# A change to a kernel

A Trainium2 kernel in Tile. Each change is traced through the code before it is run; then its result is given, and at the end why.

## The inputs

From the reference program:

~~~python
D_MODEL = 1024
BATCH = 1
SEQ = 1024
DEPTH = 2
GRID_W = 64
CTX_LEN = 256
N_MIXERS = 2
N_Q_HEADS = 16
N_KV_HEADS = 4
HEAD_DIM = 128
ATTN_WIDTH = N_Q_HEADS * HEAD_DIM
KV_WIDTH = N_KV_HEADS * HEAD_DIM
ATTN_PROJ = 2 * ATTN_WIDTH + 2 * KV_WIDTH
WINDOW = 128
BLOCK = 128
ROPE_BASE = 10000.0
CONV_WIDTH = 2 * D_MODEL
CONV_PROJ = 3 * CONV_WIDTH
CONV_K = 31
EPS = 1e-6
kernel_name = "hybrid_swa_sink_conformer_prefix_dit"
_drawn_inputs = setup_inputs
def setup_inputs(seed: int = 0) -> dict:
    key = jax.random.key(seed)
    ks = jax.random.split(key, 20)
    n_attn = (DEPTH + N_MIXERS - 1) // N_MIXERS
    n_conv = DEPTH // N_MIXERS
    nrm = jax.random.normal
    f32 = jnp.float32
    return {
        "x": nrm(ks[0], (BATCH, SEQ, D_MODEL), f32),
        "c": nrm(ks[1], (BATCH, D_MODEL), f32),
        "ctx": nrm(ks[2], (BATCH, CTX_LEN, D_MODEL), f32),
        "c_ctx": nrm(ks[3], (D_MODEL,), f32),
        "ada_w": nrm(ks[4], (DEPTH, D_MODEL, 3 * D_MODEL), f32) * D_MODEL ** -0.5,
        "ada_b": nrm(ks[5], (DEPTH, 3 * D_MODEL), f32) * 0.01,
        "norm_g": 1.0 + 0.01 * nrm(ks[6], (DEPTH, D_MODEL), f32),
        "attn_w_in": nrm(ks[7], (n_attn, D_MODEL, ATTN_PROJ), f32) * D_MODEL ** -0.5,
        "attn_sink": nrm(ks[8], (n_attn, N_Q_HEADS), f32) * 0.5,
        "attn_w_out": nrm(ks[9], (n_attn, ATTN_WIDTH, D_MODEL), f32) * ATTN_WIDTH ** -0.5,
        "conv_w_in": nrm(ks[10], (n_conv, D_MODEL, CONV_PROJ), f32) * D_MODEL ** -0.5,
        "conv_b_in": nrm(ks[11], (n_conv, CONV_PROJ), f32) * 0.01,
        "conv_dw_w": nrm(ks[12], (n_conv, CONV_K, CONV_WIDTH), f32) * CONV_K ** -0.5,
        "conv_dw_b": nrm(ks[13], (n_conv, CONV_WIDTH), f32) * 0.01,
        "conv_ln_g": 1.0 + 0.01 * nrm(ks[14], (n_conv, CONV_WIDTH), f32),
        "conv_ln_b": nrm(ks[15], (n_conv, CONV_WIDTH), f32) * 0.01,
        "conv_w_out": nrm(ks[16], (n_conv, CONV_WIDTH, D_MODEL), f32) * CONV_WIDTH ** -0.5,
        "final_g": 1.0 + 0.01 * nrm(ks[17], (D_MODEL,), f32),
    }
def setup_inputs(seed=0):
    import zlib
    import numpy as np
    out = dict(_drawn_inputs(seed))
    spreads = {}
    factors = {'ada_b': 5.506,
     'norm_g': 8.0,
     'attn_sink': 8.0,
     'conv_b_in': 54.106,
     'conv_dw_b': 64.0,
     'conv_ln_g': 64.0,
     'conv_ln_b': 64.0,
     'final_g': 31.974}
    for name, (base, spread) in spreads.items():
        noise = np.random.default_rng([zlib.crc32(name.encode()), seed]).standard_normal(out[name].shape)
        drawn = base * np.exp(spread * noise) if base else spread * noise
        out[name] = __import__('jax').numpy.asarray(drawn.astype(out[name].dtype))
    for name, factor in factors.items():
        out[name] = (out[name] * factor).astype(out[name].dtype)
    return out
~~~

## The kernel

This version passes the check below. Parts that the changes do not touch are left out, as marked.

~~~python
from contextlib import ExitStack
from collections import deque
import numpy as np
import concourse.bass as bass
import concourse.tile as tile
from concourse import mybir
from concourse._compat import with_exitstack
F32 = mybir.dt.float32
F32R = mybir.dt.float32r
AF = mybir.ActivationFunctionType
ALU = mybir.AluOpType
P = 128
D = 1024
T = 1024
CT = 256
KT = D // P
NH = 16
NG = 4
HD = 128
AW = NH * HD
KW = NG * HD
CW = 2 * D
NJ = CW // P
TAPS = 31
EPS = 1e-6
SCALE = HD ** -0.5
NEG = -1.0e30
TB = T // P
ADA_FP = ((0, 0),)
FILL = 12
DEFER = 6
EARLY = 2
FIRST = 5
EARLY_ROWS = 7
EARLY_FROM = 3
KEEP = 8
BYBLOCK = 3
ZV = (1, 4, 7)
P_COST = 1.5
D_COST = 0.75
JSPLIT = 15
ZFROM = 8
EA = 2
LOWS = 5
LATE_FROM = 7
LN_AT = (1, 6, 7)
LN1_AT = ((0, 2), (1, 0), (1, 1))
class Pages:
    def __init__(self, pool, n, tag, words):
        self.pool, self.tag, self.words = pool, tag, words
        self.free_ = deque(range(n))
        self.at = {}
        self.count = 0
    def alloc(self, dt, shape=None, name="pg"):
        if not self.free_:
            raise RuntimeError(str([t[1].name for t in self.at.values()]))
        i = self.free_.popleft()
        self.count += 1
        t = self.pool.tile([P] + list(shape or [self.words]), dt, tag=f"{self.tag}{i}",
                           name=f"{name}_{self.tag}_{self.count}", bufs=1)
        self.at[id(t)] = (i, t)
        return t
    def free(self, *ts):
        for t in ts:
            i, _ = self.at.pop(id(t))
            self.free_.append(i)
class InOrder:
    def __init__(self, tc, eng):
        self.tc, self.eng, self.on = tc, eng, False
    def __getattr__(self, name):
        f = getattr(self.eng, name)
        def call(*a, **k):
            r = f(*a, **k)
            return self.tc.keep_in_program_order(r) if self.on else r
        return call
@with_exitstack
def backbone_kernel(
    ctx_stack: ExitStack,
    tc: tile.TileContext,
    x, c, ctx, c_ctx, ada_w, ada_b, norm_g, attn_w_in, attn_sink, attn_w_out,
    conv_w_in, conv_b_in, conv_dw_w, conv_dw_b, conv_ln_g, conv_ln_b, conv_w_out, final_g,
    k_cos, k_sin, k_mask, k_ident, k_sel,
    out,
):
    nc = tc.nc
    V, A, G, PE, SY = (InOrder(tc, e) for e in (nc.vector, nc.scalar, nc.gpsimd, nc.tensor, nc.sync))
    def pin(which):
        for k, e in zip("VAGPS", (V, A, G, PE, SY)):
            e.on = k in which
    PSUM = bass.MemoryType.PSUM
    cpool = ctx_stack.enter_context(tc.tile_pool(name="cpool", bufs=1))
    pgpool = ctx_stack.enter_context(tc.tile_pool(name="pages", bufs=1))
    ps = ctx_stack.enter_context(tc.tile_pool(name="ps", bufs=2, space=PSUM))
    dr = ctx_stack.enter_context(tc.tile_pool(name="dr", bufs=1, space=bass.MemoryType.DRAM))
    pg = Pages(pgpool, 45, "page", 1024)
    hp = Pages(pgpool, 6, "half", 528)
    uid = [0]
    def nm(s):
        uid[0] += 1
        return f"{s}_{uid[0]}"
    def ps_s():
        return ps.tile([P, 1024], F32, tag="s", name=nm("pss"), bufs=2)
    oflip = [0]
    def ps_o(i=None):
        if i is None:
            oflip[0] ^= 1
            i = oflip[0]
        return ps.tile([P, 512], F32, tag=f"o{i}", name=nm("pso"), bufs=1)
    def ps_g():
        return ps.tile([P, 512], F32, tag="g", name=nm("psg"), bufs=2)
    flip = [0]
    def ps_og():
        flip[0] ^= 1
        return ps_o() if flip[0] else ps_g()
    def ctile(shape, dt, name):
        return cpool.tile(shape, dt, tag=name, name=name, bufs=1)
    def small(shape, dt=F32, name="sm", bufs=2):
        return cpool.tile(shape, dt, tag=f"{name}", name=nm(name), bufs=bufs)
    def act(out, in_, func, **kw):
        return A.activation(out=out, in_=in_, func=func, **kw)
    def tt(eng, out, a, b, op):
        return eng.tensor_tensor(out=out, in0=a, in1=b, op=op)
    def stt(out, in0, scalar, in1, op0, op1):
        return V.scalar_tensor_tensor(out=out, in0=in0, scalar=scalar, in1=in1, op0=op0, op1=op1)
    def split_lo(eng, lo, full, hi):
        return tt(eng, lo, full, hi.bitcast(F32), ALU.subtract)
    ident = ctile([P, P], F32, "ident")
    vt = ctile([P, P], F32, "vt")
    sel = ctile([P, 2], F32, "sel")
    sink = ctile([P, NH], F32, "sink")
    nsink = ctile([P, NH], F32, "nsink")
    ones = ctile([P, P], F32, "ones")
    dww = ctile([P, NJ, TAPS], F32, "dww")
# ... lines 134 to 142 left out
    def rstd_of(ssum, n, width):
        ms = small([P, width], name=f"ms{width}")
        V.tensor_scalar(out=ms, in0=ssum, scalar1=1.0 / n, scalar2=EPS, op0=ALU.mult, op1=ALU.add)
        sq = small([P, width], name=f"sq{width}")
        act(sq, ms, AF.Sqrt)
        r = small([P, width], name=f"rr{width}")
        V.reciprocal(r, sq)
        q = small([P, width], name=f"rq{width}")
        tt(V, q, r, r, ALU.mult)
        tt(V, q, q, ms, ALU.mult)
        V.tensor_scalar(out=q, in0=q, scalar1=-0.5, scalar2=1.5, op0=ALU.mult, op1=ALU.add)
        r2 = small([P, width], name=f"r2{width}")
        tt(V, r2, r, q, ALU.mult)
        return r2
    def mm3(o, wh, wl, rh, rl, start, stop):
        PE.matmul(o, wh, rh, start=start, stop=False)
        PE.matmul(o, wh, rl, start=False, stop=False)
        PE.matmul(o, wl, rh, start=False, stop=stop)
    class WStream:
        def __init__(self, srcs, nraw=2, lo_eng=None, hp=False):
            self.hp = hp
            self.srcs = srcs
            self.raw, self.hl = {}, {}
            self.nl = self.ns = 0
            self.nraw = nraw
            self.lo_eng = lo_eng or (lambda i: V)
        def load(self):
            if self.nl >= len(self.srcs) or self.nl - self.ns >= self.nraw:
                return
            i = self.nl
            r = pg.alloc(F32, [KT, P], "wraw")
            SY.dma_start(out=r, in_=self.srcs[i].rearrange("(k p) n -> p k n", p=P))
            self.raw[i] = r
            self.nl += 1
        def split(self):
            if self.ns >= self.nl:
                return
            i = self.ns
            r = self.raw.pop(i)
            h, l = pg.alloc(F32R, [KT, P], "whi"), pg.alloc(F32R, [KT, P], "wlo")
            if self.hp:
                with tc.high_priority():
                    act(h, r, AF.Copy)
                    split_lo(self.lo_eng(i), l, r, h)
            else:
                act(h, r, AF.Copy)
                split_lo(self.lo_eng(i), l, r, h)
            pg.free(r)
            self.hl[i] = (h, l)
            self.ns += 1
        def need(self, i):
            while self.ns <= i:
                self.load()
                self.split()
            return self.hl[i]
        def done(self, i):
            pg.free(*self.hl.pop(i))
    W = attn_w_in[0]
    def wcol(c0):
        return W[:, c0:c0 + P]
    wk = [wcol(AW + g * P) for g in range(NG)]
    wv = [wcol(AW + KW + g * P) for g in range(NG)]
    chunks = []
    cidx = {}
    def add_chunk(key, src):
        cidx[key] = len(chunks)
        chunks.append(src)
    for key, src in (("k", 0), wk[0]), (("q", 0), wcol(0)), (("v", 0), wv[0]):
        add_chunk(key, src)
    for h in range(NH):
        add_chunk(("z", h), wcol(AW + 2 * KW + h * P))
        if h + 1 < NH:
            add_chunk(("q", h + 1), wcol((h + 1) * P))
        if h % 4 == 3 and h + 1 < NH:
            add_chunk(("k", h // 4 + 1), wk[h // 4 + 1])
            add_chunk(("v", h // 4 + 1), wv[h // 4 + 1])
    wsA = WStream(chunks, nraw=4, lo_eng=lambda i: V if i in (2, 3) else G)
    NPR = KT // 2
    R = {}
    araw = {}
    def ada_load(pr):
        R[pr] = hp.alloc(F32, None, "arow")
        araw[pr] = [pg.alloc(F32, [2, 2, 256], "araw") for _ in range(4)]
        for i in range(4):
            for j in range(2):
                SY.dma_start(out=araw[pr][i][:, :, j],
                             in_=ada_w[0, i * 256:i * 256 + 256, j * D + pr * 256:j * D + pr * 256 + 256]
                             .rearrange("(k p) n -> p k n", p=P))
        for j in range(2):
            SY.dma_start(out=R[pr][4:5, j * 256:j * 256 + 256], in_=ada_b[0:1, j * D + pr * 256:j * D + pr * 256 + 256])
    def load_rows(src, n):
        ts = [pg.alloc(F32, [1024], "x") for _ in range(n)]
        for i in range(n):
            SY.dma_start(out=ts[i], in_=src[i * P:(i + 1) * P, :])
        return ts
    SY.dma_start(out=sel, in_=k_sel)
    xs0 = load_rows(x[0, 0:512], 4)
    ada_load(0)
    wsA.load()
    wsA.load()
    ada_load(1)
    wsA.load()
    ada_load(2)
    cx = load_rows(ctx[0], 2)
    cs = ctile([P, 16], F32, "cs")
    tp = ps_g()
    PE.transpose(tp[:, 0:32], crow, ident[0:32, 0:32])
    act(cs, tp[:, 0:16], AF.Silu)
    V.tensor_copy(vt[:, 96:112], tp[:, 16:32])
    hp.free(crow_pg)
    c4 = ctile([P, KT, 4], F32R, "c4")
    csv = cs.rearrange("p (r k) -> p k r", r=2)
    V.tensor_copy(c4[:, :, 0:2], csv)
    tt(V, c4[:, :, 2:4], csv, c4[:, :, 0:2].bitcast(F32), ALU.subtract)
    def sumsq(tok, acc):
        junk = pg.alloc(F32, [1024], "junk")
        act(junk, tok, AF.Square, accum_out=acc)
        pg.free(junk)
    def normalise(ts, engs):
        n = len(ts)
        ss = small([P, n], name=f"ssx{n}", bufs=2)
        for i in range(n):
            sumsq(ts[i], ss[:, i:i + 1])
        r = rstd_of(ss, D, n)
        for i in range(n):
            engs[i].tensor_scalar(out=ts[i], in0=ts[i], scalar1=r[:, i:i + 1], scalar2=1.0, op0=ALU.mult, op1=ALU.mult)
    mods = [ctile([P, 4, 2], F32, f"mod{pr}") for pr in range(NPR)]
    Hh, Hl = [], []
    Hc = []
    cf = ctile([P, KT, 4], F32, "cf")
    G.memset(cf[:, :, 2:4], 0.0)
    V.tensor_copy(cf[:, :, 0:2], csv)
    def modulated(psrc, dsts, s, b, n, lo_eng):
        f = pg.alloc(F32, [1024], "hf")
        V.tensor_scalar(out=f[:, 0:n], in0=psrc, scalar1=s, scalar2=b, op0=ALU.mult, op1=ALU.add)
        for dh, dl, view in dsts:
            act(dh, view(f), AF.Copy)
            split_lo(lo_eng, dl, view(f), dh)
        pg.free(f)
    def ada_split(pr):
        for i in range(4):
            if (pr, i) not in ADA_FP:
                raw = araw[pr][i]
                rv = raw.rearrange("p a b c -> p a (b c)")
                h, l = pg.alloc(F32R, [2, 512], "ahi"), pg.alloc(F32R, [2, 512], "alo")
                act(h, rv, AF.Copy)
                split_lo(V, l, rv, h)
                pg.free(raw)
                araw[pr][i] = (h, l)
# ... lines 292 to 305 left out
    def ada_cols(pr):
        rw, m = R.pop(pr), mods[pr]
        cps = ps_o(1)
        for i in range(4):
            PE.matmul(cps[:, 2 * i:2 * i + 2], rw[0:5, i * P:(i + 1) * P], sel[0:5], start=True, stop=True)
        hp.free(rw)
        with tc.high_priority():
            V.tensor_copy(m[:, 0:2], cps[:, 0:4].rearrange("p (a b) -> p a b", b=2))
            for i in range(2):
                V.tensor_scalar(out=m[:, 2 + i], in0=cps[:, 4 + 2 * i:6 + 2 * i], scalar1=1.0,
                                scalar2=vt[:, 96 + 2 * pr + i:97 + 2 * pr + i], op0=ALU.add, op1=ALU.mult)
    def turn(ts, kt, bank):
        tp = bank()
        for i in range(len(ts)):
            PE.transpose(tp[:, i * P:(i + 1) * P], ts[i][:, kt * P:(kt + 1) * P], ident)
        return tp
    def x_tile(tp, kt, half, eng):
        if half == 0:
            Hh.append(pg.alloc(F32R, [1024], "hh"))
            Hl.append(pg.alloc(F32R, [1024], "hl"))
        sl = slice(half * 512, half * 512 + 512)
        m, i = mods[kt // 2], kt % 2
        with tc.high_priority():
            modulated(tp, [(Hh[kt][:, sl], Hl[kt][:, sl], lambda f: f[:, 0:512])], m[:, 2 + i, 0:1], m[:, i, 0:1], 512, eng)
    def c_tile(kt, bank=1):
        m, i = mods[kt // 2], kt % 2
        if kt % 4 == 0:
            Hc.append((pg.alloc(F32R, [4, CT], "hch"), pg.alloc(F32R, [4, CT], "hcl")))
        h, l = (t[:, kt % 4] for t in Hc[kt // 4])
        modulated(turn(cx, kt, lambda: ps_o(bank))[:, 0:CT], [(h, l, lambda f: f[:, 0:CT])],
                  m[:, 2 + i, 1:2], m[:, i, 1:2], CT, V)
        if kt == KT - 1:
            pg.free(*cx)
    def x_mm(kt, half, acc, which):
        sl = slice(half * 512, half * 512 + 512)
        for n in which:
            w = wsA.hl[n]
            mm3(acc[n], w[0][:, kt], w[1][:, kt], Hh[kt][:, sl], Hl[kt][:, sl], kt == 0, kt == KT - 1)
# ... lines 344 to 391 left out
    def vt_split(vf, n, dh, dl):
        tp = ps_o()
        for i in range(n // P):
            PE.transpose(tp[:, i * P:(i + 1) * P], vf[:, i * P:(i + 1) * P], ident)
        t3 = tp[:, 0:n].rearrange("p (a b) -> p a b", b=P)
        act(dh, t3, AF.Copy)
        split_lo(V, dl, t3, dh)
# ... lines 399 to 410 left out
    ozd = dr.tile([NH, P, T], F32, tag="ozd", name="ozd")
# ... lines 412 to 421 left out
    def turn_vecs():
        tp = ps_o()
        PE.transpose(tp[:, 0:96], vecs[0:96], ident[0:96, 0:96])
        V.tensor_copy(vt[:, 0:96], tp[:, 0:96])
        hp.free(vecs_pg)
        tp = ps_o()
        PE.transpose(tp[:, 0:32], abrow[0:32], ident[0:32, 0:32])
        V.tensor_copy(abt, tp[:, 0:32])
        hp.free(ab_pg)
    abt = ctile([P, 32], F32, "abt")
    gd = [dr.tile([1, D], F32, tag=f"gd{i}", name=f"gd{i}") for i in range(2)]
    mod1 = ctile([P, 16], F32, "mod1")
    acc_a = mask_pg[:, 768:1024]
    ada_raw = [cpool.tile([P, n], F32, tag=t, name=t + "_raw", bufs=1)[:, 0:256]
# ... lines 436 to 438 left out
    def after(ins, anchor=anchor):
        if anchor:
            tc.add_manual_dep(ins.ins, anchor[0].ins.name, mybir.DependencyInfo(
                mybir.DependencyClass.NoSync, mybir.DependencyReason.DATA), reason="behind the softmax")
    def ada_rest():
        todo = [(l, c0) for l, c0 in [(0, 2048 + 256 * i) for i in range(4)] + [(1, 256 * i) for i in range(12)]]
        todo = [(l, c0, kt) for l, c0 in todo for kt in range(KT)]
        def load(i):
            l, c0, kt = todo[i]
            SY.dma_start(out=ada_raw[i % 2], in_=ada_w[l, kt * P:(kt + 1) * P, c0:c0 + 256])
        load(0)
        for i, (l, c0, kt) in enumerate(todo):
# ... lines 451 to 453 left out
            if kt == 0:
                after(V.tensor_scalar(out=acc_a, in0=raw, scalar1=cs[:, kt:kt + 1], scalar2=None, op0=ALU.mult))
                for b in range(2):
                    col = (c0 - 2048 if l == 0 else 1024 + c0) // P + b
                    bs = slice(b * P, b * P + P)
                    stt(acc_a[:, bs], ident, abt[:, col:col + 1], acc_a[:, bs], ALU.mult, ALU.add)
            else:
                after(stt(acc_a, raw, cs[:, kt:kt + 1], acc_a, ALU.mult, ALU.add))
            yield
            if kt < KT - 1:
# ... lines 464 to 477 left out
    NK = NJ // 2
    wolA, wolC = (dr.tile([2, NK, P, 2, 512], F32, tag=n, name=n) for n in ("wolA", "wolC"))
    def pair_rows(ap, m, kk):
        return ap[kk * 256:kk * 256 + 256, m * 512:m * 512 + 512].rearrange("(a p) n -> p a n", p=P)
    def low_parts():
        items = [(pair_rows(w, m, kk), d[m, kk]) for w, d in ((Wo, wolA), (Wp, wolC)) for m in range(2) for kk in range(NK)]
        for src, dst in items:
            raw = pg.alloc(F32, [2, 512], "low")
            SY.dma_start(out=raw, in_=src)
            yield "open"
            for b in range(2):
# ... lines 489 to 500 left out
    def proj_attn():
        st, oz = {}, {}
        todo = {"load": 0, "split": 0}
        def load(i):
            s, kk = seqB[i]
            h, m = subs[s]
            w, wl = pg.alloc(F32, [2, 512], "wo"), pg.alloc(F32R, [2, 512], "wol")
            SY.dma_start(out=w, in_=pair_rows(Wo, m, kk))
            SY.dma_start(out=wl.bitcast(F32), in_=wolA[m, kk])
            st[i] = [w, wl]
            if m == 0:
                f = pg.alloc(F32, [2, 512], "ozf")
                SY.dma_start(out=f, in_=ozd[2 * kk:2 * kk + 2, :, h * 512:h * 512 + 512].rearrange("a p n -> p a n"))
                oz[(h, kk)] = f
        def split(i):
            s, kk = seqB[i]
            h, m = subs[s]
            w, wl = st[i]
            wh = pg.alloc(F32R, [2, 512], "woh")
            act(wh, w, AF.Copy)
            pg.free(w)
            st[i] = (wh, wl)
            if m == 0:
                f = oz[(h, kk)]
                oh, ol = pg.alloc(F32R, [2, 512], "ozh"), pg.alloc(F32R, [2, 512], "ozl")
                act(oh, f, AF.Copy)
                split_lo(V, ol, f, oh)
                pg.free(f)
                oz[(h, kk)] = (oh, ol)
        def ahead(i, nl, ns):
            while todo["load"] <= min(i + nl, len(seqB) - 1):
                load(todo["load"])
                todo["load"] += 1
            while todo["split"] <= min(i + ns, len(seqB) - 1):
                split(todo["split"])
                todo["split"] += 1
        def block(s, kk, b, acc, w, o):
            for e in range(2):
                lh, ll = (t[:, e, b * P:b * P + P] for t in o)
                for a, c in ((lh, w[0]), (lh, w[1]), (ll, w[0])):
                    PE.matmul(acc, a, c[:, e], start=kk == 0 and e == 0 and a is lh and c is w[0],
                              stop=kk == NK - 1 and e == 1 and a is ll)
                    yield
        for i in range(EA):
            ahead(i, 0, -1)
            yield
        ahead(0, 1, 0)
        yield
        banks = {4: ps_g(), 5: ps_g()}
        for i in range(EARLY_ROWS):
            ahead(i, EA, min(1, EARLY_ROWS - 1 - i))
            for b in range(2):
                yield from block(0, i, b, banks[4 + b], st[i], oz[(0, i)])
# ... lines 554 to 559 left out
        for i, (s, kk) in enumerate(seqB):
            h, m = subs[s]
            acc = [banks[b] for b in ((4, 5, 0, 1), (2, 3, 4, 5), (0, 1, 4, 5), (2, 0, 3, 1))[s]]
            ahead(i, EA, 0)
            if kk == 4:
                xr = [pg.alloc(F32, [2, 512], "xr") for _ in range(2)]
# ... lines 566 to 569 left out
            if i >= len(seqB) - BYBLOCK:
                ahead(i, EA, 1)
                held.append((kk, w, o))
                bgA(s, kk)
# ... lines 574 to 581 left out
            for b in range(2 if i < EARLY_ROWS else 0, 4):
                run(block(s, kk, b, acc[b], w, o))
                if b == 2:
                    ahead(i, EA, 1)
            pg.free(*w)
            if m:
# ... lines 588 to 593 left out
    def evac0(s, b, acc, xr):
# ... lines 595 to 602 left out
        tt(V, t, acc, gbc0[0][:, ns], ALU.mult)
        tt(G if b % 2 and s < len(subs) - 1 else V, t, t, xr[b // 2][:, b % 2], ALU.add)
        if b % 2:
            pg.free(xr[b // 2])
# ... lines 607 to 610 left out
        if m == 0:
            return
        tt(V, ss[:, 0:1], ss[:, 0:1], ss[:, 1:2], ALU.add)
        r = rstd_of(ss[:, 0:1], D, 1)
        for m in range(2):
# ... lines 616 to 625 left out
    def turn_in(h, kt):
# ... lines 627 to 635 left out
        with tc.high_priority():
            modulated(tp, [(H2h[(h, kt)], H2l[(h, kt)], lambda f: f[:, 0:512].rearrange("p (n a) -> p a n", a=2))],
                      mod1[:, 8 + kt:9 + kt], mod1[:, kt:kt + 1], 512, V if h or kt % 2 == 0 else G)
        if kt % 4 == 3:
            pg.free(*(x1.pop(("n", kt // 4, i)) for i in range(2)))
    x1d = dr.tile([T, D], F32, tag="x1d", name="x1d")
# ... lines 642 to 644 left out
    def early_proj():
        pg.free(*Hh, *Hl, cos, sin)
        for v in projA:
            if v == "early":
                break
            yield
# ... lines 651 to 653 left out
    def gemm_half(wc, half, o):
        wh, wl = wc
        sl = slice(half * 512, half * 512 + 512)
        for kt in range(KT):
            PE.matmul(o, wh[:, kt], Hh[kt][:, sl], start=kt == 0, stop=False)
            yield
            PE.matmul(o, wh[:, kt], Hl[kt][:, sl], start=False, stop=False)
            yield
            PE.matmul(o, wl[:, kt], Hh[kt][:, sl], start=False, stop=kt == KT - 1)
            yield
    def rope(o, sl, dh, dl, eng):
        qe, qs, m = (hp.alloc(F32, None, "rope") for _ in range(3))
        e, w, r = qe[:, 0:512], qs[:, 0:512], m[:, 0:512]
        act(e, o, AF.Copy)
        A.dma_start(out=w[0:64], in_=e[64:128])
        A.dma_start(out=w[64:128], in_=e[0:64])
        tt(V, r, o, cos[:, sl], ALU.mult)
        tt(G, w, w, sin[:, sl], ALU.mult)
        tt(eng, r, r, w, ALU.add)
        act(dh, r, AF.Copy)
        split_lo(G, dl, r, dh)
        hp.free(qe, qs, m)
    vlate = {}
    def finish(kind, n, half, o, d):
        sl = slice(half * 512, half * 512 + 512)
        if kind in "kv" and half == 2:
            c = kvt[n][2]
            if kind == "k":
                act(c[:, 0], o[:, 0:CT], AF.Copy)
                split_lo(V, c[:, 1], o[:, 0:CT], c[:, 0])
                return None
        if kind in "qk":
            return rope(o, sl, d[0][:, sl], d[1][:, sl], G if kind == "q" and n else V)
        if kind == "z":
            act(d[:, sl], o, AF.Tanh, scale=0.5)
            stt(d[:, sl], d[:, sl], 1.0, o, ALU.add, ALU.mult)
            return None
        w = CT if half == 2 else 512
        f = hp.alloc(F32, None, "vf")
        act(f[:, 0:w], o[:, 0:w], AF.Copy)
        def tail():
            if half == 2:
                vt_split(f, CT, *(c[:, i].rearrange("p (a b) -> p a b", b=P) for i in (2, 3)))
            else:
                vt_split(f, 512, *(t[:, half * 4:half * 4 + 4] for t in d))
            hp.free(f)
        return tail
    def target(kind, n):
        if kind == "q":
            qt[n] = d = (pg.alloc(F32R, [1024], "qh"), pg.alloc(F32R, [1024], "ql"))
        elif kind == "k":
            kvt[n] = [pg.alloc(F32R, [1024], "kh"), pg.alloc(F32R, [1024], "kl"), pg.alloc(F32R, [4, CT], "kvc")]
            d = kvt[n][0:2]
        elif kind == "v":
            kvt[n] += [pg.alloc(F32R, [TB, P], "vh"), pg.alloc(F32R, [TB, P], "vl")]
            d = kvt[n][3:5]
        else:
            zt[n] = d = pg.alloc(F32, [1024], "zs")
        return d
    def gemm_ctx(wc, o):
        for kt in range(KT):
            h, l = (t[:, kt % 4] for t in Hc[kt // 4])
            for a, b in ((0, h), (0, l), (1, h)):
                PE.matmul(o[:, 0:CT], wc[a][:, kt], b, start=kt == 0 and a == 0 and b is h, stop=kt == KT - 1 and a == 1)
                yield
    PARTS = {"q": (0, 1), "z": (0, 1), "k": (0, 1, 2), "v": (2, 0, 1)}
    def job(key):
        kind, n = key
        i = cidx[key]
        wc = wsA.need(i)
        d = target(kind, n)
        wsA.load()
        late = None
        for half in PARTS[kind]:
            o = ps_g()
            gh = gemm_ctx(wc, o) if half == 2 else gemm_half(wc, half, o)
            for m, _ in enumerate(gh):
                yield
                if m == DEFER - 1 and late:
                    late()
            if half == PARTS[kind][0] and wsA.ns <= i + 1:
                wsA.split()
                wsA.load()
            late = finish(kind, n, half, o, d)
        if late:
            vlate[n] = late
        wsA.done(i)
        if key == ("v", NG - 1):
            for t in Hc:
                pg.free(*t)
    def run(gen):
        for _ in gen:
            pass
    fillq = deque()
    finished = set()
    def fill(n, until=None):
        while n > 0 and fillq and until not in finished:
            try:
                next(fillq[0][1])
                n -= 1
            except StopIteration:
                finished.add(fillq.popleft()[0])
    def enqueue(key):
        fillq.append((key, job(key)))
    ptile = {}
    def scores(h, qb):
        g = h // 4
        q = qt[h]
        kk = kvt[g]
        c = kk[2]
        k0, k1 = max(qb - 1, 0), min(qb + 1, TB - 1)
        nw = (k1 - k0 + 1) * P
        s = ps_s()
        w0 = 512 - nw
        qsl = slice(qb * P, qb * P + P)
        ksl = slice(k0 * P, k0 * P + nw)
        for n, (a, b) in enumerate(((0, 0), (0, 1), (1, 0))):
            PE.matmul(s[:, w0:512], q[a][:, qsl], kk[b][:, ksl], start=n == 0, stop=n == 2)
            PE.matmul(s[:, 512:768], q[a][:, qsl], c[:, b], start=n == 0, stop=n == 2)
        p = pg.alloc(F32, [1024], "p")
        sc8 = small([P, 3], name="sc", bufs=6)
        nmx, l0, ri = (sc8[:, i:i + 1] for i in range(3))
        w = nw + CT
        G.tensor_copy(p[:, w:w + 1], nsink[:, h:h + 1])
        sc = dict(scale=-SCALE, scalar=nsink[:, h:h + 1], op0=ALU.add, op1=ALU.min, accum_out=nmx)
        if qb == TB - 1:
            ttr = V.tensor_tensor_reduce(
                out=p[:, 0:w].rearrange("p (a b) -> p a b", a=2),
                in0=s[:, w0:768].rearrange("p (a b) -> p a b", a=2),
                in1=mask.rearrange("p (a b) -> p a b", a=2)[:, :, 0:256],
                **sc)
        else:
            ttr = V.tensor_tensor_reduce(out=p[:, 0:w], in0=s[:, w0:768], in1=mask[:, 640 - w:640], **sc)
        act(p[:, 0:w + 1], p[:, 0:w + 1], AF.Exp, bias=nmx, scale=-1.0, accum_out=l0)
        V.reciprocal(ri, l0)
        anchor_scale[:] = [G.tensor_scalar(out=p[:, 0:w], in0=p[:, 0:w], scalar1=ri, scalar2=1.0, op0=ALU.mult, op1=ALU.mult)]
        ptile[(h, qb)] = p
    def transposes(h, qb):
        p = ptile.pop((h, qb))
        k0, k1 = max(qb - 1, 0), min(qb + 1, TB - 1)
        nb = k1 - k0 + 1
        tb = ps_s()
        ql = qb % 4
        rels = []
        for kb in range(k1, k0 - 1, -1):
            rel = 1 - (kb - qb)
            rels.append(rel)
            PE.transpose(tb[:, rel * P:(rel + 1) * P], p[:, (kb - k0) * P:(kb - k0 + 1) * P], ident)
        for i in range(2):
            PE.transpose(tb[:, (3 + i) * P:(4 + i) * P], p[:, (nb + i) * P:(nb + i + 1) * P], ident)
        pg.free(p)
        tv = tb[:, 0:640].rearrange("p (a b) -> p a b", b=P)
        for r0, r1 in (((0, 2), (3, 5)) if qb == 0 else ((1, 5),) if qb == TB - 1 else ((0, 5),)):
            b0 = 1 + ql + 4 * r0
            bs = slice(b0, b0 + 4 * (r1 - r0 - 1) + 1, 4)
            act(pthi[:, bs], tv[:, r0:r1], AF.Copy)
            anchor[:] = [split_lo(V, ptlo[:, bs], tv[:, r0:r1], pthi[:, bs])]
    def pv(h, half):
        g = h // 4
        c, vh, vl = kvt[g][2:5]
        o = ps_o()
        q0 = half * 4
        work = [(*(c[:, n, i * P:i * P + P] for n in (2, 3)), slice(13 + 4 * i, 17 + 4 * i), slice(0, 512)) for i in range(2)]
        for kb in range(max(q0 - 1, 0), min(q0 + 4, TB - 1) + 1):
            qa, qz = max(kb - 1, q0), min(kb + 1, q0 + 3)
            b0 = 1 + 4 * (1 - (kb - qa)) + (qa - q0)
            n = qz - qa + 1
            if n == 1 and kb > qa:
                work.append((vh[:, kb], vl[:, kb], slice(0, 5, 4), slice(256, 512)))
            elif n == 1:
                work.append((vh[:, kb], vl[:, kb], slice(9, 22, 12), slice(0, 256)))
            else:
                work.append((vh[:, kb], vl[:, kb], slice(b0, b0 + 5 * (n - 1) + 1, 5),
                             slice((qa - q0) * P, (qz - q0 + 1) * P)))
        for n, (a, b, ps_, os_) in enumerate(work):
            last = n == len(work) - 1
            PE.matmul(o[:, os_], a, pthi[:, ps_], start=n == 0, stop=False)
            PE.matmul(o[:, os_], a, ptlo[:, ps_], start=False, stop=False)
            PE.matmul(o[:, os_], b, pthi[:, ps_], start=False, stop=last)
        sl = slice(half * 512, half * 512 + 512)
        oz = hp.alloc(F32, None, "oz")
        stt(oz[:, 0:512], o, 0.5, zt[h][:, sl], ALU.mult, ALU.mult)
        SY.dma_start(out=ozd[h, :, sl], in_=oz[:, 0:512])
        hp.free(oz)
        if half:
            pg.free(zt.pop(h))
            pg.free(*qt.pop(h))
    pin("P")
    tps = []
    while ctodo:
        c_tile(ctodo.popleft(), len(ctodo) % 2)
        if len(tps) < 2:
            tps.append(turn(xs1, len(tps), ps_g))
    d0 = [target(kind, 0) for kind in "kqv"]
    tails = []
    def finished0(half, acc, which=range(3)):
        for n in which:
            t = finish("kqv"[n], 0, half, acc[n], d0[n])
            if t:
                tails.append(t)
    finished0(0, acc0)
    for kind, n in (("k", 0), ("v", 2)):
        o = ps_g()
        for _ in gemm_ctx(wsA.hl[n], o):
            pass
        t = finish(kind, 0, 2, o, d0[n])
        if t:
            tails.append(t)
        x_tile(tps.pop(0), n // 2, 1, V)
    sa = ps_s()
    acc1 = [sa[:, 0:512], sa[:, 512:1024], ps_g()]
    for kt in range(KT):
        x_mm(kt, 1, acc1, range(3))
        if kt + 2 < KT:
            x_tile(turn(xs1, kt + 2, lambda: ps_o(kt % 2)), kt + 2, 1, G if kt % 2 else V)
        if kt >= 2 and tails:
            tails.pop(0)()
        if kt == 0:
            wsA.load()
        if kt == 5:
            pg.free(*xs1)
            wsA.split()
            scores(0, 0)
    for i in range(3):
        wsA.done(i)
    wsA.nraw = 2
    wsA.load()
    finished0(1, acc1, (2, 0, 1))
    turn_vecs()
    steps = [(h, qb) for h in range(NH) for qb in range(TB)]
    lows = low_parts()
    lstate = ["shut"]
    pvq = deque()
    enqueue(("z", 0))
    enqueue(("q", 1))
    fill(18)
    tails.pop()()
    for _ in range(2):
        next(adag)
    for i, (h, qb) in enumerate(steps):
        if qb == 0:
            for n in (() if h % 4 == 3 else (h + 1,) if h % 4 or not h else (h, h + 1)):
                enqueue(("z", n))
                if n + 1 < NH:
                    enqueue(("q", n + 1))
        if (h, qb) == (NH - 1, EARLY_FROM):
            run(lows)
            for _ in range(EA + 1):
                next(projA)
            fillq.append((("wo", 0), early_proj()))
        if lstate[0] == "open" or h and (h % 4 < 3 or qb < LOWS):
            lstate[0] = next(lows, "shut")
        nxt = steps[i + 1] if i + 1 < len(steps) else None
        regroup = nxt and nxt[1] == 0 and nxt[0] % 4 == 0
        if nxt and nxt[1] == 0:
            fill(1000, ("q", h + 1))
        if nxt and not regroup:
            scores(*nxt)
        if not regroup:
            fill(FILL)
        if pvq:
            pv(*pvq.popleft())
        if regroup:
            g = nxt[0] // 4
            old = kvt[g - 1]
            run(job(("k", g)))
            transposes(h, qb)
            run(job(("v", g)))
            pv(h, 1)
            pg.free(*old)
            scores(*nxt)
            vlate.pop(g)()
            continue
        transposes(h, qb)
        if qb % 4 == 3:
            pvq.append((h, qb // 4))
        for _ in range(2 if qb == 1 or qb == 6 and h % 2 else 1):
            next(adag, None)
    while pvq:
        fill(12)
        pv(*pvq.popleft())
    fill(1000)
    pg.free(*kvt[NG - 1])
    pg.free(mask_pg)
    def gate_rows(i):
        t = pg.alloc(F32, [1024], "gate")
        SY.dma_start(out=t, in_=gd[i].partition_broadcast(P).rearrange("p o d -> p (o d)"))
        return t
    for _ in adag:
        pass
    stt(mod1[:, 8:16], mod1[:, 8:16], 1.0, vt[:, 104:112], ALU.add, ALU.mult)
    gbc0.append(gate_rows(0))
    dwr = pg.alloc(F32, [1024], "dwr"), pg.alloc(F32, [1024], "dwr")
    for i in range(2):
        G.memset(dwr[i][0:32, :], 0.0)
        SY.dma_start(out=dwr[i][0:TAPS, :], in_=conv_dw_w[0, :, i * 1024:(i + 1) * 1024])
    def turn_taps(q):
        o = ps_o()
        for i in range(4):
            j = q * 4 + i
            PE.transpose(o[:, i * 32:(i + 1) * 32], dwr[j // 8][0:32, (j % 8) * P:(j % 8 + 1) * P], ident[0:32, 0:32])
        V.tensor_copy(dww[:, q * 4:q * 4 + 4, :], o[:, 0:128].rearrange("p (a b) -> p a b", b=32)[:, :, 0:TAPS])
        if q == 3:
            pg.free(*dwr)
            sum_taps()
    for q in range(4):
        later.append(lambda q=q: turn_taps(q))
    W1 = conv_w_in[0]
    border = []
    nz = 0
    for j in range(NJ):
        border += [("gl", j), ("a", j)]
        if ZFROM <= j < NJ - 1:
            border.append(("z", nz))
            nz += 1
    border += [("z", j) for j in range(nz, NJ)]
    off = {"a": 0, "gl": CW, "z": 2 * CW}
    boff = {"a": 0, "gl": 16, "z": 32}
    wsB = WStream(hp=True, lo_eng=lambda i: V if i % 3 == 0 and i > 3 else G, srcs=[W1[:, off[k] + j * P:off[k] + (j + 1) * P] for k, j in border])
    zsd = dr.tile([NJ, P, T], F32, tag="zsd", name="zsd")
    ubuf, usbuf = [], []
    for t in ("pthi", "ptlo"):
        f = cpool.tile([P, 5, 528], F32, tag=t, name=nm("ubuf"), bufs=1)
        ubuf += [f[:, 0:2], f[:, 2:4]]
        usbuf.append(f[:, 4])
    for u in ubuf:
        G.memset(u[:, :, 0:8], 0.0)
        G.memset(u[:, :, 520:528], 0.0)
    wsum = ctile([P, NJ, 16], F32, "wsum")
    def sum_taps():
        V.tensor_copy(wsum[:, :, 0:1], dww[:, :, 0:1])
        tt(V, wsum[:, :, 1:16], dww[:, :, 2:31:2], dww[:, :, 1:30:2], ALU.add)
    dwb2 = ctile([P, NJ], F32, "dwb2")
    V.tensor_scalar(out=dwb2, in0=vt[:, 48:64], scalar1=2.0, scalar2=None, op0=ALU.mult)
    G.memset(ones, 1.0 / CW)
    vpg = {}
    conv = {}
    dq, pq = deque(), deque()
    vsum = []
    def v2(ap):
        return ap.rearrange("p (a b) -> p a b", b=256)
    def conv_dve(j, n0, n1):
# ... lines 996 to 1000 left out
        else:
            acc = ps_s()
            e, sm = acc[:, 0:n], acc[:, 512:512 + n]
        while st["us"] is None:
            yield
        off = n0 - st["n0"]
        us = st["us"]
        last = first_sub[0] if n0 == 256 else None
        def chain(ins):
            nonlocal last
            if last is not None:
                tc.add_manual_dep(ins.ins, last.ins.name, mybir.DependencyInfo(
                    mybir.DependencyClass.NoSync, mybir.DependencyReason.DATA), reason="interleave")
            last = ins
        for i in range(16):
# ... lines 1016 to 1019 left out
            else:
                chain(stt(e, ui, w, e, ALU.mult, ALU.add))
            yield
            w = wsum[:, j, i:i + 1]
            ui = us[:, n0 + i:n0 + i + n]
            if i == 0:
                chain(V.tensor_scalar(out=sm, in0=ui, scalar1=w, scalar2=dwb2[:, j:j + 1], op0=ALU.mult, op1=ALU.add))
            else:
                chain(stt(sm, ui, w, sm, ALU.mult, ALU.add))
            yield
        while not st["done"]:
            yield
        o = st["odd"]
        if j not in vpg:
            vpg[j] = pg.alloc(F32, [2, 512], "v")
        v = vpg[j][:, :, n0:n1]
        tt(V, v[:, 1], sm, o[:, off + 1:off + n + 1], ALU.subtract)
        yield
        tt(V, v[:, 0], e, o[:, off:off + n], ALU.add)
        yield
        tt(V, v[:, 1], v[:, 1], e, ALU.subtract)
        yield
        if n1 == st["n1"]:
            hp.free(o)
        if j == 1 and not vsum:
            vsum.append(pg.alloc(F32, [2, 512], "vsum"))
        if j >= 1:
            vs = vsum[0][:, :, n0:n1]
            tt(V, vs, vpg[0][:, :, n0:n1] if j == 1 else vs, v, ALU.add)
            yield
        opened.discard((j, n0))
    def conv_pool(j, n0, n1):
        u, st = ubuf[j % 4], conv[(j, n0)]
        n = n1 - n0
        while any(k[0] == j - 2 for k in opened):
            yield
        st["us"] = us = usbuf[j % 2]
        ue = n0 + n + 15
        tt(G, us[:, n0:ue], u[:, 1, n0:ue], u[:, 0, n0 + 1:ue + 1], ALU.add)
        st["odd"] = o = hp.alloc(F32, None, "odd")
        act(o[:, 0:n + 1], u[:, 0, n0 + 1:n0 + n + 2], AF.Identity, scale=dww[:, j, 1:2], bias=vt[:, 48 + j:49 + j])
        yield
        for i in range(1, 15):
            p = hp.alloc(F32, None, "prod")
            act(p[:, 0:n + 1], u[:, 0, n0 + 1 + i:n0 + n + 2 + i], AF.Copy, scale=dww[:, j, 2 * i + 1:2 * i + 2])
            tt(G, o[:, 0:n + 1], o[:, 0:n + 1], p[:, 0:n + 1], ALU.add)
            hp.free(p)
            yield
        st["done"] = True
    opened = set()
    def conv_unit(j, n0, n1, whole=None):
        if (j, n0) not in conv:
            st = {"done": False, "us": None, "n0": n0, "n1": whole or n1}
            conv[(j, n0)] = st
            if whole and whole > n1:
                conv[(j, n1)] = st
            pq.append(conv_pool(j, n0, whole or n1))
        opened.add((j, n0))
        dq.append(conv_dve(j, n0, n1))
    rot = [0]
    budget = {"d": 0.0, "p": 0.0}
    def pump(q, key, dt, cost):
        budget[key] = min(budget[key] + dt, 30.0)
        while q and budget[key] >= cost:
            try:
                next(q[0])
                budget[key] -= cost
            except StopIteration:
                q.popleft()
    def advance(dt):
        pump(pq, "p", dt, P_COST)
        pump(dq, "d", dt, D_COST)
    def vh(j, half):
        return vpg[j][:, :, half * 256:half * 256 + 256]
    def layer_norm(half):
# ... lines 1095 to 1100 left out
        for j in range(NJ):
            v = vh(j, half)
            sub = tt(V, v, v, v2(mu), ALU.subtract)
            if not first_sub:
                first_sub.append(sub)
            if j == 0:
                act(v2(qs), v, AF.Square)
            else:
                sq = hp.alloc(F32, None, "sqv")
                act(v2(sq[:, 0:512]), v, AF.Square)
                tt(V, qs, qs, sq[:, 0:512], ALU.add)
                hp.free(sq)
            yield 1.3
# ... lines 1114 to 1126 left out
        for j in range(NJ):
            v = vh(j, half)
            tt(V, v, v, v2(rb), ALU.mult)
            act(v, v, AF.Silu, scale=vt[:, 64 + j:65 + j], bias=vt[:, 80 + j:81 + j])
            yready.add((j, half))
            yield 1.1
            if (j, half) in spilled:
# ... lines 1134 to 1141 left out
    def late_seq():
        yield from layer_norm(0)
        for j in range(JSPLIT, NJ):
            conv_unit(j, 256, 512)
        while dq or pq:
            advance(2.6)
            yield 2.6
        yield from layer_norm(1)
    lnq = deque([late_seq()])
    gates = deque()
    def ln_run(budget, opened_gates=0):
        for _ in range(opened_gates):
            gates.append(1)
        while lnq and budget > 0:
            if held_at and not gates:
                return
            if held_at:
# ... lines 1159 to 1171 left out
    zsp = pg.alloc(F32, [2, 512], "zsb")
    yready, spilled = set(), set()
    zbuf = [zsp]
    def b_mm(i, half):
        wh, wl = wsB.need(i)
        if i < FIRST or late:
            o = ps_g()
        else:
            o = ps_og()
        sl = slice(half * 512, half * 512 + 512)
        for kt in range(KT):
# ... lines 1183 to 1185 left out
            if kt == 3:
                advance(2.6)
        kind, j = border[i]
        cur[0] = i
        bias = vt[:, boff[kind] + j:boff[kind] + j + 1]
        if kind == "gl":
            with tc.high_priority():
                act(sigt[(j, half)], o, AF.Sigmoid, bias=bias)
        elif kind == "a":
            u = ubuf[j % 4]
            while any(k[0] == j - 4 for k in opened):
                advance(2.6)
            with tc.high_priority():
                stt(u[:, :, 8 + half * 256:264 + half * 256], v2(o), bias, v2(sigt[(j, half)]), ALU.add, ALU.mult)
            if j < EARLY:
                conv_unit(j, *((248, 512) if half else (0, 248)))
            elif half:
                conv_unit(j, 0, 512 if j < JSPLIT else 256, 512)
        else:
# ... lines 1205 to 1209 left out
            else:
                spilled.add((j, half))
                SY.dma_start(out=zsd[j, :, sl], in_=zs)
        late_now()
        if not late:
            advance(2.6)
    class SigHalves(dict):
        def __missing__(self, key):
            return sigp[:, key[1]]
    sigt = SigHalves()
    def late_now():
        if ("a", NJ - 1) not in border[:cur[0]]:
            return
        late0.append(1)
        if len(late0) == LATE_FROM:
            while dq or pq:
                advance(2.6)
            late.append(1)
        if late:
            ln_run(5.2, len(late) in LN_AT)
            late.append(1)
    wst, gst, x2 = {}, {}, {}
    def tok_rows(ap, h, b):
        n0 = h * 256 + b % 2 * P
        return ap.rearrange("(n a) d -> a n d", a=2)[b // 2, n0:n0 + P]
    def w_load(i):
        s, kk = seqB[i]
        m = subs[s][1]
        w, wl = pg.alloc(F32, [2, 512], "wo"), pg.alloc(F32R, [2, 512], "wol")
        SY.dma_start(out=w, in_=pair_rows(Wp, m, kk))
        SY.dma_start(out=wl.bitcast(F32), in_=wolC[m, kk])
        wst[i] = [w, wl]
    def w_split(i):
        w, wl = wst[i]
        wh = pg.alloc(F32R, [2, 512], "woh")
        act(wh, w, AF.Copy)
        pg.free(w)
        wst[i] = (wh, wl)
    def g_split(s, k):
        h, m = subs[s]
        if (h, k) not in gst:
            t = pg.alloc(F32R, [2, 2, 256], "gs")
            act(t[:, 0], vh(k, h), AF.Copy)
            split_lo(V, t[:, 1], vh(k, h), t[:, 0])
            gst[(h, k)] = t
            vdone(k, h)
    def vdone(k, h):
        if h:
            pg.free(vpg.pop(k))
    def evac1(s, b, acc):
# ... lines 1260 to 1268 left out
        tt(V, t, acc, gbc[:, ns], ALU.mult)
        tt(G if b % 2 and s < len(subs) - 1 else V, t, t, xr, ALU.add)
        if b % 2:
            pg.free(x2["xr"])
# ... lines 1273 to 1278 left out
        for m in range(2):
            t = x2[(m, b // 2)]
            tt(V if m or s == len(subs) - 1 else G, t[:, b % 2], t[:, b % 2], fg[:, m * 512:m * 512 + 512], ALU.mult)
        tt(V, ss[:, 0:1], ss[:, 0:1], ss[:, 1:2], ALU.add)
        r = rstd_of(ss[:, 0:1], D, 1)
        for m in range(2):
# ... lines 1285 to 1294 left out
    def bgB(s, kk):
        ln_run(14.0, (s, kk) in LN1_AT)
    def proj_out():
        todo = {"load": 0, "split": 0, "g": 0}
        def ahead(i, nl, ns, ng):
            while todo["load"] <= min(i + nl, len(seqB) - 1):
                w_load(todo["load"])
                todo["load"] += 1
            while todo["split"] <= min(i + ns, len(seqB) - 1):
                w_split(todo["split"])
                todo["split"] += 1
            while todo["g"] <= min(i + ng, len(seqB) - 1):
                s, kk = seqB[todo["g"]]
                for e in range(2):
                    g_split(s, 2 * kk + e)
                todo["g"] += 1
        ahead(0, 0, 0, -len(seqB))
        yield
        ahead(0, EA, 1, 0)
        yield
        ta, tb = ps_s(), ps_s()
        banks = [ta[:, 0:512], ta[:, 512:1024], tb[:, 0:512], tb[:, 512:1024], ps_g(), ps_g()]
        held = []
        for i, (s, kk) in enumerate(seqB):
            ahead(i, EA, 0, 0)
            h, m = subs[s]
            if s == 2 and kk == 0:
# ... lines 1322 to 1325 left out
            def block(b, kk=kk, wh=wh, wl=wl, gh=gh, acc=acc):
                bs = slice(b % 2 * P, b % 2 * P + P)
                for e in range(2):
                    lh, ll = gh[e][:, 0, b // 2, bs], gh[e][:, 1, b // 2, bs]
                    PE.matmul(acc[b], lh, wh[:, e], start=kk == 0 and e == 0, stop=False)
                    PE.matmul(acc[b], lh, wl[:, e], start=False, stop=False)
                    PE.matmul(acc[b], ll, wh[:, e], start=False, stop=kk == NK - 1 and e == 1)
            if i >= len(seqB) - BYBLOCK:
                ahead(i, EA, 1, 1)
                held.append(block)
                if kk == NK - 1:
# ... lines 1337 to 1341 left out
            for b in range(4):
                block(b)
                if b == 1:
                    ahead(i, EA, 1, 1)
            pg.free(wh, wl)
            for e in range(2):
                if m or (h == 0 and 2 * kk + e >= KEEP):
                    pg.free(gst.pop((h, 2 * kk + e)))
            bgB(s, kk)
            if kk == NK - 1:
                if s == 2:
                    while used:
                        pg.free(used.pop(0))
                for b in range(4):
                    evac1(s, b, acc[b])
    projB = proj_out()
    def bgA(s, kk):
        if s == 2 and kk == 6:
            wsB.load()
            wsB.load()
        if s == 3 and kk >= 5:
            wsB.split()
        for _ in range(2 if kk >= 2 else 0):
            if later:
                later.popleft()()
# ... lines 1367 to 1396 left out
    SY.dma_start(out=fg, in_=final_g.partition_broadcast(P))
    while len([1 for j, h in yready if h == 0]) < NJ:
        ln_run(5.2, 3)
    gates.clear()
    run(projB)
def _constants():
    f = np.float32
    grid_w, base, half = 64, 10000.0, HD // 2
# ... lines 1405 to 1414 left out
    prev = np.where(j >= i, f(0), f(NEG)).astype(f)
    nxt = np.where(j <= i, f(0), f(NEG)).astype(f)
    k_mask = np.concatenate([prev, z, nxt, z, z], 1)
    sel = np.zeros((P, 2), f)
    sel[[0, 2, 4], 0] = 1
    sel[[1, 3, 4], 1] = 1
    return {"k_cos": k_cos, "k_sin": k_sin, "k_mask": k_mask, "k_ident": np.eye(P, dtype=f), "k_sel": sel}
_INS = ["x", "c", "ctx", "c_ctx", "ada_w", "ada_b", "norm_g", "attn_w_in", "attn_sink", "attn_w_out",
        "conv_w_in", "conv_b_in", "conv_dw_w", "conv_dw_b", "conv_ln_g", "conv_ln_b", "conv_w_out", "final_g"]
_OUTS = [((1, T, D), "float32")]
def kernel(**inputs):
# ... lines 1426 to 1430 left out
    for name, a in named:
        arrays[f"in_{name}_dram"] = np.ascontiguousarray(a)
        args.append(nc.dram_tensor(f"in_{name}_dram", a.shape, mybir.dt.from_np(a.dtype), kind="ExternalInput").ap())
    for i, (shape, dtype) in enumerate(_OUTS):
        dt = mybir.dt.from_np(np.dtype(dtype))
        args.append(nc.dram_tensor(f"out_{i}_dram", shape, dt, kind="ExternalOutput").ap())
# ... lines 1437 to 1441 left out
~~~

## The check

Each version is built for the chip and then run in the instruction-level simulator with its race detector on. The run must end, and the outputs must be finite and agree with the reference within bounds. A version can fail by a data race, a semaphore race, a deadlock, NaN or inf, wrong values, a read of memory that it has not written, or a refusal by the build. The simulator fills memory that was never written with NaN and refuses most reads of bytes that still belong to an earlier tile. Tile gives a tile its slot at its first write; tiles of one tag take their slots in the order in which the code first writes them, while other ready work may be reordered; a deadlock over slots is found when the kernel is built.

## Change 1, to the kernel above

~~~diff
--- before.py
+++ after.py
@@ -27,7 +27,7 @@
 NEG = -1.0e30
 TB = T // P
 ADA_FP = ((0, 0),)
-FILL = 12
+FILL = (12, 15, 11)
 DEFER = 6
 EARLY = 2
 FIRST = 5
@@ -210,9 +210,11 @@
     for key, src in (("k", 0), wk[0]), (("q", 0), wcol(0)), (("v", 0), wv[0]):
         add_chunk(key, src)
     for h in range(NH):
-        add_chunk(("z", h), wcol(AW + 2 * KW + h * P))
+        zq = [(("z", h), wcol(AW + 2 * KW + h * P))]
         if h + 1 < NH:
-            add_chunk(("q", h + 1), wcol((h + 1) * P))
+            zq.insert(1 if h < 4 or h % 4 == 3 else 0, (("q", h + 1), wcol((h + 1) * P)))
+        for key, src in zq:
+            add_chunk(key, src)
         if h % 4 == 3 and h + 1 < NH:
             add_chunk(("k", h // 4 + 1), wk[h // 4 + 1])
             add_chunk(("v", h // 4 + 1), wv[h // 4 + 1])
@@ -890,12 +892,13 @@
     tails.pop()()
     for _ in range(2):
         next(adag)
+    scores(0, 1)
     for i, (h, qb) in enumerate(steps):
         if qb == 0:
             for n in (() if h % 4 == 3 else (h + 1,) if h % 4 or not h else (h, h + 1)):
-                enqueue(("z", n))
-                if n + 1 < NH:
-                    enqueue(("q", n + 1))
+                for key in ((("z", n), ("q", n + 1)) if n < 4 or n % 4 == 3 else (("q", n + 1), ("z", n))):
+                    if key[1] < NH:
+                        enqueue(key)
         if (h, qb) == (NH - 1, EARLY_FROM):
             run(lows)
             for _ in range(EA + 1):
@@ -905,12 +908,13 @@
             lstate[0] = next(lows, "shut")
         nxt = steps[i + 1] if i + 1 < len(steps) else None
         regroup = nxt and nxt[1] == 0 and nxt[0] % 4 == 0
-        if nxt and nxt[1] == 0:
+        ahead = steps[i + 2] if i + 2 < len(steps) else None
+        if ahead and ahead[1] == 0:
             fill(1000, ("q", h + 1))
-        if nxt and not regroup:
-            scores(*nxt)
+        if ahead and ahead[0] // 4 == h // 4:
+            scores(*ahead)
         if not regroup:
-            fill(FILL)
+            fill(FILL[0 if h < 4 else 1 if h % 4 == 0 else 2])
         if pvq:
             pv(*pvq.popleft())
         if regroup:
@@ -923,6 +927,7 @@
             pg.free(*old)
             scores(*nxt)
             vlate.pop(g)()
+            scores(*ahead)
             continue
         transposes(h, qb)
         if qb % 4 == 3:
~~~

### Trace

1. The diff, hunk by hunk.
 - `FILL` becomes `(12, 15, 11)`: the number of generator steps taken per attention step.
 - The chunk list places `("q", h+1)` before `("z", h)` for h >= 4 with h % 4 != 3. This touches `cidx` and the weight pages.
 - `scores(0, 1)` is added before the loop: one more "s" PSUM tile, one more `p` page and one more "sc" tile.
 - The enqueue order in the loop follows the same rule, with a guard `key[1] < NH`.
 - `ahead = steps[i + 2]` replaces `nxt` for scores and for the drain to `("q", h + 1)`. The fill amount is chosen by head.
 - The regroup branch adds `scores(*ahead)` after `vlate.pop(g)()`.

2. Does the chunk order match the job order? For h = 4 the list holds q5, z4, and the queue for n = 4 also yields q5, z4. For h = 7 both give z7, q8, then k2, v2. For n = 14 both give q15, z14. For n = 15 the guard drops q16. `wsA.need(i)` therefore sees consecutive indices, and `lo_eng` for indices 2 and 3 still names v0 and z0. This hunk closes.

3. PSUM slots of tag "s" (2 slots, two banks each). The order of first writes is s(0,0), s(0,1), s(0,2), tb(0,0), s(0,3), tb(0,1). Each s tile's reader is its `tensor_tensor_reduce`, which waits for no later s tile. Each tb is read by `act(pthi...)` and `split_lo`. `sa` needs one slot while s(0,0) uses the other, and `finished0(1, acc1, ...)` is emitted before `scores(0, 1)`. There is no cycle. The "sc" tag has 6 slots, and at most three score tiles are pending before their transposes.

4. Are the operands of the earlier scores present? At (h,6), `ahead` is (h+1,0), and `fill(1000, ("q", h + 1))` comes first, so q(h+1) is complete. At (3,6), `ahead` is (4,0). The test `ahead[0] // 4 == h // 4` is 1 == 0, so it is skipped. At (3,7), `ahead` is (4,1) and is skipped at the top; the regroup issues `scores(*nxt)` = (4,0) and then `scores(*ahead)` = (4,1). At (4,0), `ahead` is (4,2). Each pair is scored once, and `ptile` has its key before each `transposes`. At (15,6) and (15,7) `ahead` is None.

5. Pages (45). Fixed ones are Hh and Hl 16, Hc 4, cos and sin 2, mask 1, one kv group 5: 28 in all. The weight stream peaks at 2 current + 2 next + 2 raw = 6. The `p` tiles reach 3. With q first, late in head 4 the live ones are q4, q5, q6 (6 pages) and z4 (1): 7. The sum is 28 + 6 + 3 + 7 = 44, plus one "low" page gives 45. The rest of `low_parts` is left out, so this total cannot be settled exactly; the printed allocations fit.

6. When does each z value get written relative to `pv`? The read is `stt(oz[:, 0:512], o, 0.5, zt[h][:, sl], ...)`. The write is in `finish("z")`: `act(d[:, sl], o, AF.Tanh, scale=0.5)`, then `stt(d[:, sl], ...)`. A z or q job yields 24 times per half (8 kt, 3 matmuls) and 48 in all. `finish` for half 0 is reached only when the generator is resumed after its 24th yield, that is on the 25th `next`. `StopIteration` does not reduce `n` in `fill`.

7. Heads 0 to 3. The order is z0, q1, z1, q2, with 18 yields taken before the loop and 12 per step. z(h) starts at yield 96h of this order. By (h,4) the total is 18 + 96h + 60, so z(h) is already complete. `fill(1000, ("q", 4))` at (3,6) ends with q4, the last key queued, so the queue is empty when group 1 begins.

8. Group 1 starts its count from zero at (4,0). The order is q5 0-48, z4 48-96, q6 96-144, z5 144-192, q7 192-240, z6 240-288, z7 288-336, q8 336-384. (4,0) enqueues the first four, (5,0) enqueues q7 and z6, and (6,0) enqueues z7 and q8.
 `pvq` gets (h,0) at qb = 3 and pops it at qb = 4 after that step's fill, so five fills of the head precede `pv(h, 0)`.

9. Head 4: 5 x 15 = 75 at `pv(4, 0)`. z4's half 0 needs 48 + 25 = 73, so it is written. The head ends at 120. `pv(4, 1)` at (5,0) runs at 131, past the 97 that ends z4.

10. Head 5: 120 + 55 = 175 at `pv(5, 0)`; the requirement is 144 + 25 = 169. Written. At (5,6) the count before that step's fill is 120 + 66 = 186, so q6 is finished and the drain is a no-op. The head ends at 120 + 88 = 208. `pv(5, 1)` at (6,0) runs at 219, against 193.

11. Head 6: five fills of 11 give 208 + 55 = 263 at `pv(6, 0)`. z6 starts at 240, so it has advanced 23 yields. Its half 0 write needs 265. Could another call close the gap of two? The only other fill in the loop is `fill(1000, ("q", h + 1))`, guarded by `ahead[1] == 0`, which is true only at qb = 6. At (6,4) `ahead` is (6,6). The regroup branch is not entered. Nothing closes the gap.

12. What does `pv(6, 0)` then read? `zt[6]` exists, because `target("z", 6)` ran on the job's first `next`, so Python raises no KeyError. The page has been allocated under a new tile name, but neither half has been written. The 24th matmul of z6's half 0 is not yet emitted, and Tanh comes later still in program order. Dependencies follow traced order: the later `act` is a write after this read, so no semaphore can make the read wait for it. The tile takes its slot only at its first write, so the read meets bytes never written under this tile, a recycled page that belonged to another tile. The same happens at (10,4) and (14,4), since groups 2 and 3 repeat the counts.

13. Is the count sensitive to an omitted line? `gemm_half`, `job`, `fill`, `finish`, `pv` and the loop are all printed. `proj_attn` enters the queue only at (15,3). The unseen parts of `low_parts` and `ada_rest` advance through their own `next` calls and not through `fill`. The figure 263 against 265 stands.

14. Head 7 for completeness: the head starts at 296, and `pv(7, 0)` runs at 351 against 288 + 25 = 313. It is written, and the drain at (7,6) completes q8. Heads 4, 5 and 7 are sound; only the third head of each later group is short.

15. Weighing. The two-ahead scores, slots, chunk order and regroup close. The page total is tight but not shown to overflow. The fault that does not depend on the schedule is the emission order at (6,4): `pv(6, 0)` reads `zt[6][:, 0:512]` two generator steps before its write is emitted. A finite wrong value or a NaN would come only after this read. The forecast is a refused read of a tile that has not been written.

Verdict before the run: it reads memory that it has not written, or goes out of bounds (chance of passing: 5 in 100).

### Result

The version read memory that it had not written, or went out of bounds.

~~~text
RuntimeError: Attempt to read data for sbuf tensor zs_page_272_3823 (id: 480) accessed memory that's potentially conflicting with
  - p_page_260_3592 (line 59, id: 454)
~~~

## Trying a fix

Steps 11 and 12: `zs_page_272_3823` is likely head 6's z tile, read before its first write, over bytes still `p_page_260_3592`'s. `pv(6, 0)` needs two more yields. Raising only the third `FILL` entry supplies them, also for heads 10 and 14, and keeps the new order.

~~~diff
--- before.py
+++ after.py
@@ -28,5 +28,5 @@
 TB = T // P
 ADA_FP = ((0, 0),)
-FILL = (12, 15, 11)
+FILL = (12, 15, 12)
 DEFER = 6
 EARLY = 2
~~~

Head 5 now reads z at 120 + 60 = 180 against 169, and head 6 at 216 + 60 = 276 against 265. At (6,0) the count reaches 228, short of z6 at 241, so the printed page total stays 44. Head 15 finishes z15 at (15,2), and early projection makes only 24 steps before `pv(15, 0)`, far short of loading that row. The left-out `low_parts` pages and a fault hidden by the first remain small risks. Chance of passing: 88 in 100.

The patched version passed the check.

The run confirms that one more yield per step in the third class clears the read and that the page total fits; nothing ran on a chip. It is a cure by counting: the write is now emitted first, but `pv` still tests nothing. The rate of 11 is given up. Head 4 keeps its margin of two, 75 against 73, the next place to mend. The forecast on early projection rests partly on left-out `seqB` lines.

## Why change 1 failed

The deciding rule comes from the code's emission order: a read traced before its write gets no wait for it, however the engines are scheduled. What protected these lines was the old order, with z first. Its drain at (4,7) lifted the count from 84 to 96, head 4 ended at 108 and head 5 at 204, so `pv(6, 0)` ran at 264 against 192 + 25 = 217. A chip would multiply stale bytes into the output (not run).

The trace in hindsight. Step 11 decided it. One number is false: step 7, "By (h,4) the total is 18 + 96h + 60". At (0,6) the count is 18 + 72 = 90, and `fill(1000, ("q", h + 1))` drains q1 to 96, so head 1 starts at 120. The total by (h,4) is 24 + 96h + 60 for h = 1 to 3; the first half of z(h) needs 96h + 25, so its conclusion holds. Step 5 rests on the left-out `low_parts`; the first run reached the simulator, which settles its space doubt, and the patched version passed too. The repeats at (10,4) and (14,4) follow from the counts, but the failing run stopped at its first error.

To carry over. When a change reorders background jobs or alters how many generator steps are taken per iteration, count the steps at every head of a group and compare them with the step that emits each write before its consumer; the first head, or the last, does not stand for the rest.
